# A change to a kernel

A Trainium2 kernel in raw Bass. Each change is traced through the code before it is run; then its result is given, and at the end why.

## The inputs

From the reference program:

~~~python
D_MODEL = 1024
BATCH = 1
SEQ = 1024
DEPTH = 2
DEC_BATCH = 1
DEC_SEQ = 64
PAST_LEN = 128
CHUNK = 64
PLE_DIM = 256
ALPHA = (2 * DEPTH) ** 0.25
BETA = (8 * DEPTH) ** -0.25
NORM_EPS = 1e-5
A_WIDTH = D_MODEL // 2
A_BLOCKS = 8
A_BLOCK_DIM = A_WIDTH // A_BLOCKS
A_CONV = 4
A_C = 8.0
B_HEADS = 4
B_HEAD_DIM = 128
B_WIDTH = B_HEADS * B_HEAD_DIM
B_CONV = 4
C_HEAD_DIM = 64
C_WIDTH = D_MODEL // 2
C_HEADS = C_WIDTH // C_HEAD_DIM
C_DECAY_LORA = 64
C_AAA_LORA = 64
C_GATE_LORA = 128
C_LNX_EPS = 64e-5
C_PROJ = 3 * C_WIDTH + C_DECAY_LORA + C_AAA_LORA + C_GATE_LORA
D_HEADS = 4
D_Q_LORA = 384
D_KV_LORA = 256
D_NOPE = 128
D_ROPE = 64
D_V = 128
D_WIDTH = D_HEADS * D_V
D_PROJ = D_Q_LORA + D_KV_LORA + D_ROPE
MLA_SCALE = (D_NOPE + D_ROPE) ** -0.5
ROPE_THETA = 10000.0
Q_BLOCK = 128
D_FF = 2816
FFN_CONV = 3
IN0 = 2 * A_WIDTH + 4 * B_WIDTH + 2 * B_HEADS
IN1 = C_PROJ + D_PROJ
kernel_name = 'hybrid_streaming_encoder_step'
~~~

The reference program's inputs, by name, type and shape:

~~~text
x_prompt: float32 [1, 1024, 1024]
x_sample: float32 [1, 64, 1024]
state_a_conv: float32 [1, 3, 512]
state_a_h: float32 [1, 512]
state_b_conv: float32 [1, 3, 1536]
state_b_s: float32 [1, 4, 128, 128]
state_c_shift: float32 [1, 1, 1792]
state_c_s: float32 [1, 8, 64, 64]
cache_d_ckv: float32 [1, 128, 256]
cache_d_krope: float32 [1, 128, 64]
state_ffn_conv: float32 [2, 1, 2, 5632]
p_prompt: float32 [2, 1, 1024, 256]
p_sample: float32 [2, 1, 64, 256]
w_in0: float32 [1024, 3080]
a_conv_w: float32 [4, 512]
a_conv_b: float32 [512]
a_w_r: float32 [8, 64, 64]
a_b_r: float32 [512]
a_w_i: float32 [8, 64, 64]
a_b_i: float32 [512]
a_lambda: float32 [512]
b_conv_w: float32 [4, 1536]
b_a_log: float32 [4]
b_dt_bias: float32 [4]
b_norm_g: float32 [128]
w_out0: float32 [1024, 1024]
w_in1: float32 [1024, 2496]
c_mu: float32 [1792]
c_w0: float32 [512]
c_w2: float32 [64, 512]
c_a0: float32 [512]
c_a2: float32 [64, 512]
c_g2: float32 [128, 512]
c_k_k: float32 [512]
c_k_a: float32 [512]
c_r_k: float32 [8, 64]
c_lnx_g: float32 [512]
c_lnx_b: float32 [512]
d_qa_g: float32 [384]
d_w_qb: float32 [384, 768]
d_kva_g: float32 [256]
d_w_kvb: float32 [256, 1024]
w_out1: float32 [1024, 1024]
ln_mix_g: float32 [2, 1024]
ln_mix_b: float32 [2, 1024]
ffn_w_up: float32 [2, 1024, 5632]
ffn_conv_w: float32 [2, 3, 5632]
ffn_conv_b: float32 [2, 5632]
ffn_w_down: float32 [2, 2816, 1024]
ln_ffn_g: float32 [2, 1024]
ln_ffn_b: float32 [2, 1024]
ple_w_gate: float32 [2, 1024, 1024]
ple_b_gate: float32 [2, 1024]
ple_w_proj: float32 [2, 256, 1024]
~~~

## The kernel

This version passes the check below. Parts that the changes do not touch are left out, as marked.

~~~python
def _np():
    import numpy as np
    return np
def column_plan():
    names = [("a_conv_w0", 4), ("a_conv_w1", 4), ("a_conv_w2", 4), ("a_conv_w3", 4)]
    plan, at = {}, 0
    for name, n in [("conv0_w0", 16), ("conv0_w1", 16), ("conv0_w2", 16), ("conv0_w3", 16), ("conv0_b", 16),
                    ("a_b_r", 4), ("a_b_i", 4), ("a_lambda", 4), ("b_norm_g", 1), ("c_mu", 14), ("c_w0", 4), ("c_a0", 4),
                    ("c_k_k", 4), ("c_k_a", 4), ("c_r_k", 4), ("c_lnx_g", 4), ("c_lnx_b", 4), ("d_qa_g", 3), ("d_kva_g", 2)]:
        plan[name] = at
        at += n
    for layer in range(2):
# ... lines 13 to 18 left out
    plan, at = {}, 0
# ... lines 20 to 27 left out
    plan, at = {}, 0
# ... lines 29 to 32 left out
S0, P0, NT = 4, 72, 1096
def lay_out(inp):
    np = _np()
# ... lines 36 to 50 left out
    def full(w):
        for m in range(w.shape[1] // 128):
            units.append(unit(w[:, m * 128:(m + 1) * 128]))
# ... lines 54 to 65 left out
        downs(10)
    def ple(layer):
# ... lines 68 to 74 stand in the diff
    w1 = a["w_in1"]
    full(w1[:, :1792])
    full(w1[:, 1792:2432])
    full(np.concatenate([w1[:, 2432:2496], w1[:, 2432:2496]], 1))
# ... lines 79 to 91 left out
    def col(v):
        return np.asarray(v).reshape(-1, 128).T
# ... lines 94 to 114 left out
    small = np.zeros((128, nsmall), f32)
# ... lines 116 to 126 left out
    swap = np.zeros((128, 128), f32)
    swap[(t // 64) * 64 + (t % 64 + 32) % 64, t] = 1
    sput("half_swap", swap)
    sput("pair_upper", (t[:, None] % 64 <= np.arange(64)[None, :]).astype(f32))
# ... lines 131 to 141 stand in the diff
    sput("hist_conv0", hist.reshape(3, 16, 128).transpose(2, 1, 0))
    sput("h0", a["state_a_h"].reshape(4, 128).T)
# ... lines 144 to 146 left out
    pos = np.zeros(NT, f32)
# ... lines 148 to 167 left out
def gather(r):
    np = _np()
    op, _ = out_plan()
    def rows(v, at, n):
        return np.ascontiguousarray(v[:, :, at:at + n].transpose(2, 1, 0).reshape(1, n, -1))
    def kept(name, tiles, each):
        return r["kept"][:, op[name]:op[name] + tiles * each].reshape(128, tiles, each)
# ... lines 175 to 178 left out
    for at in (3, 0):
        out.append(rows(conv[:, 0:4], at, 3))
    for at in (1, 0):
        out.append(rows(h, at, 1)[0])
    for at in (3, 0):
# ... lines 184 to 186 left out
    for at in (1, 0):
# ... lines 188 to 193 left out
    for at in (2, 0):
        out.append(np.stack([rows(f[:, i * 44:(i + 1) * 44], at, 2) for i in range(2)]))
    return tuple(out)
def build(nc, io, NU):
# ... lines 198 to 202 left out
    ds = bass.ds
    NB, BW = 4, NT // 4
    TILE = NT * 4
    cp, NCOL = column_plan()
    sp_, NSMALL = small_plan()
# ... lines 208 to 212 left out
    with ctx:
        def sb(name, shape, dt=F32):
            return ctx.enter_context(nc.sbuf_tensor(name, shape, dt))
        def sem(name):
            return ctx.enter_context(nc.semaphore(name))
        RAW = sb("RAW", [128, 2, 1024])
        WHI = sb("WHI", [128, 2, 1024], F32R)
        WLO = sb("WLO", [128, 2, 1024], F32R)
# ... lines 221 to 227 stand in the diff
        LAM = sb("LAM", [128, 16])
        KOC = [sb("KOC%d" % p, [128, 4]) for p in range(2)]
        base = -(-nc.sbuf_base // 32) * 32
        SLAB = (nc.sbuf_usable_end - base) // 32 * 32
        PS = ctx.enter_context(nc.psum_tensor("PS", [128, 8, 512], F32))
        def at(name, shape, offset, dt=F32):
            assert offset % 32 == 0
            n = 4
            for x in shape[1:]:
                n *= x
            assert offset + n <= SLAB, (name, offset + n, SLAB)
            return nc.alloc_sbuf_tensor_at(name, shape, dt, offset=base + offset)
        XH = at("XH", [128, 8, NT], 0, F32R)
        XL = at("XL", [128, 8, NT], 8 * TILE, F32R)
        AR = 16 * TILE
# ... lines 243 to 250 stand in the diff
                [4 * TILE + n * SET for n in range(8)] + [12 * TILE + n * SET for n in range(6)]]
        def pair(name, n):
            return [at("%s%d" % (name, p), [128, 4, 128], SETS[p][n]) for p in range(2)]
        KT, QT, VT, DA, DB, EG, LM = [pair(x, n) for n, x in enumerate(("KT", "QT", "VT", "DA", "DB", "EG", "LM"))]
        TA, TT, WW, VB, KO, RR, VN = [pair(x, 7 + n) for n, x in enumerate(("TA", "TT", "WW", "VB", "KO", "RR", "VN"))]
        SP, SS = at("SP", [128, 4, 128], AR + 16 * TILE + 14 * SET), at("SS", [128, 4, 128], AR + 16 * TILE + 15 * SET)
        RN = [at("RN%d" % n, [128, NT], AR + (18 + n) * TILE) for n in range(4)]
# ... lines 258 to 323 left out
        def small(name, n, first=0):
            return SMALL[:, sp_[name] + first:sp_[name] + first + n]
        IDENT, ONES, UPPER = small("identity", 128), small("ones", 128), small("upper", 128)
        def col(name, j=0):
            return COL[:, cp[name] + j:cp[name] + j + 1]
        def col_at(name, j):
            return COL[:, ds(cp[name] + j, 1)]
        BETA = BETA36[:, :].rearrange("p (c h) -> p c h", h=4)
        PSBA = PS[:, 7, 0:72].rearrange("p (c j) -> p c j", j=8)
        def col4(name):
            return COL[:, cp[name]:cp[name] + 4]
        GATE = nc.dram_tensor("gate_rows", [4, 128, NT], F32).ap()
# ... lines 336 to 339 left out
        ZROW = nc.dram_tensor("z_rows", [4, 128, NT], F32).ap()
        params_in, x_in = sem("params_in"), sem("x_in")
        raw_in = [sem("raw_in0"), sem("raw_in1")]
        hi_split, unit_split = sem("hi_split"), sem("unit_split")
        unit_done, part_done = sem("unit_done"), sem("part_done")
        slot_act, slot_dve = sem("slot_act"), sem("slot_dve")
        xh_ready, xl_ready = sem("xh_ready"), sem("xl_ready")
        row_out = [sem("row_out0"), sem("row_out1")]
        conv_done = sem("conv_done")
        dve_step, act_step = sem("dve_step"), sem("act_step")
        ba_done, ba_copied = sem("ba_done"), sem("ba_copied")
        eps_set = sem("eps_set")
        ba_split, g_ready, ba_act, ba_vec = sem("ba_split"), sem("g_ready"), sem("ba_act"), sem("ba_vec")
        rg_done, rg_read, rg_vec, rg_act = sem("rg_done"), sem("rg_read"), sem("rg_vec"), sem("rg_act")
        silu_done, lam_vec, lam_act, gate_in = sem("silu_done"), sem("lam_vec"), sem("lam_act"), sem("gate_in")
# ... lines 355 to 360 stand in the diff
        gdn_act = [sem("gdn_act%d" % p) for p in range(2)]
# ... lines 362 to 387 left out
            "c_ready", "lora_in", "c_state_in", "c_state_set", "c_state_out")]
# ... lines 389 to 394 stand in the diff
        def down_unit(l, g):
            return OUT_UNIT[l] + 8 + 6 * g + 8
        class Stages:
            def __init__(self, *names):
                self.index = {n: k + 1 for k, n in enumerate(names)}
                self.count = len(names)
            def at(self, i, name):
                return i * self.count + self.index[name] + 1
# ... lines 403 to 412 left out
        class Steps:
# ... lines 414 to 421 left out
            def enter(self, i, per, first=0):
                self.n -= first * per
                self.i, self.per, self.start = i, per, self.n
            def leave(self, count):
                assert self.n - self.start == self.per, (self.n - self.start, self.per)
                self.n, self.i = self.start + self.per * count, None
        def banks(slot, width=BW):
            return PS[:, 4 * slot:4 * slot + 4, 0:width]
        def rows(x, width=BW):
            return x.rearrange("p (b n) -> p b n", n=width)
# ... lines 432 to 440 left out
            def at(self, j, name):
                return j[0] * self.count + (self.index[name] + self.count * j[1])
# ... lines 443 to 468 left out
        def is_first(j, p):
            return isinstance(j[0], int) and j == (0, 0) and p == 0
# ... lines 471 to 527 left out
        def matmul_unit(slot, ring, first, nk, hi, lo, width=BW):
            for b in range(NB):
                n, last = 0, None
                for k in range(nk):
                    w = slice(first + k * 128, first + (k + 1) * 128)
                    for wt, r in ((WHI, hi), (WHI, lo), (WLO, hi)):
                        last = nc.tensor.matmul(PS[:, 4 * slot + b, 0:width], wt[:, ring, w],
                                                r[:, k, b * width:(b + 1) * width],
                                                start=n == 0, stop=n == 3 * nk - 1)
                        n += 1
            return last
        @block.sync
        def _(sp):
# ... lines 541 to 595 left out
            sp.dma_start(io["kept"], KEPT[:, :]).then_inc(outs_done, 16)
            sp.wait_ge(outs_done, 16)
        @block.gpsimd
        def _(pool):
# ... lines 600 to 606 stand in the diff
                        pool.wait_ge(raw_in[s], 16 * i + 16)
                        pool.wait_ge(unit_done, 2 * i + s + 1)
                        nc.gpsimd.tensor_tensor(WHI[:, s, :], RAW[:, s, :], ZERO.to_broadcast([128, 1024]), ALU.add)\
                            .then_inc(hi_split, 1)
                        pool.wait_ge(hi_split, 2 * i + s + 1)
                        nc.gpsimd.tensor_tensor(WLO[:, s, :], RAW[:, s, :], WHI[:, s, :], ALU.subtract)\
                          .then_inc(unit_split, 1)
            def norm_low(n):
                for k in range(8):
                    pool.wait_ge(ln_hi, 2 * k + 2 + 16 * n)
                    nc.gpsimd.tensor_tensor(XL[:, k, :], Y[:, k, :], XH[:, k, :], ALU.subtract).then_inc(ln_lo, 1)
            def layer_end(l, last):
                first = OUT_UNIT[l]
                norm_low(2 * l)
                split_units((first + 10) // 2, (first + 76) // 2)
# ... lines 622 to 627 stand in the diff
                    nc.gpsimd.tensor_tensor(LM[p][:, :, :], DB[p][:, :, :], heads_of(level_mask(l)), ALU.mult).then_inc(s, 1)
# ... lines 629 to 631 left out
                elif name == "blocks":
# ... lines 633 to 635 left out
                    nc.gpsimd.tensor_tensor(QT[p][:, :, :], QT[p][:, :, :], EG[p][:, :, :], ALU.mult).then_inc(s, 1)
# ... lines 637 to 642 stand in the diff
            def c_step(name, j, p):
# ... lines 644 to 646 left out
                for h in range(2):
                    last = nc.gpsimd.tensor_tensor(A_B[p][half(h), :, half(h)], ARI[p][half(h), :, 0:64], zeros(h), ALU.add)
# ... lines 649 to 659 left out
            layer_end(1, NU // 2)
# ... lines 661 to 674 stand in the diff
                for k in range(8):
                    for x, w in ((XH, WBAH), (XL, WBAH), (XH, WBAL)):
                        last = nc.tensor.matmul(PS[:, 7, 8 * c:8 * c + 8], x[:, k, t0:t0 + 128],
# ... lines 678 to 704 stand in the diff
                    last = nc.tensor.matmul(PS[:, bank, 128 * h:128 * h + 128], lhs[:, h, :], rhs[:, h, :],
# ... lines 706 to 781 left out
            def up(l, g, unit):
                for t in range(4):
                    pe.wait_ge(unit_split, unit + t + 1)
                    matmul_unit(t % 2, t % 2, 0, 8, XH, XL).then_inc(unit_done, 1)
            def down(l, g, unit, slots=True):
                pe.wait_ge(h_done, g + 2 + 12 * l)
                for m in range(8):
                    if m % 4 == 0:
                        pe.wait_ge(unit_split, unit + m // 4 + 1)
# ... lines 791 to 795 left out
                    last.then_inc(part_done if m % 4 < 3 else unit_done, 1)
# ... lines 797 to 802 stand in the diff
                        pe.wait_ge(out_read, 2 * i + s + 1 + 10 * l)
                        matmul_unit(s, s, 0, 8, XH, XL).then_inc(unit_done, 1)
# ... lines 805 to 807 left out
                for t in range(4):
                    pe.wait_ge(unit_split, first + 8 + t + 1)
                    if t >= 2:
                        pe.wait_ge(up_read, t + 45 * l)
                    matmul_unit(t % 2, t % 2, 0, 8, XH, XL).then_inc(unit_done, 1)
                with pe.Fori(1, 11) as g:
                    for t in range(4):
                        pe.wait_ge(unit_split, 6 * g + first + 6 + t + 1)
                        pe.wait_ge(up_read, 4 * g + t + 45 * l)
                        pe.wait_ge(down_read, 8 * g - 7 + min(t, 1) + 90 * l)
                        matmul_unit(t % 2, t % 2, 0, 8, XH, XL).then_inc(unit_done, 1)
# ... lines 819 to 881 left out
            for j in range(10):
                t0 = P0 + 128 * j if j < 8 else (NT if j == 8 else S0)
# ... lines 884 to 892 left out
            def scores(i, hh, n):
                t0, nq = queries(n)
# ... lines 895 to 906 left out
            def weigh(i, hh, n):
                t0, nq = queries(n)
# ... lines 909 to 1021 left out
            for m in range(5):
# ... lines 1023 to 1028 left out
                if m:
# ... lines 1030 to 1032 left out
                    for n in range(NB):
                        last = nc.tensor.matmul(PS[:, 4 + n, 0:BW], PAIR_ONES, SQC[(m - 1) % 2][:, n * BW:(n + 1) * BW],
                                                start=True, stop=True)
                    last.then_inc(f_var, 1)
            layer_end(1)
# ... lines 1038 to 1132 stand in the diff
                t0 = tile_columns(j, p)
# ... lines 1134 to 1141 stand in the diff
                    nc.scalar.activation(DA[p][:, :, :], DA[p][:, :, :], ACT.Exp)
                    nc.scalar.activation(DB[p][:, :, :], DB[p][:, :, :], ACT.Exp, scale=-1.0)
                    nc.scalar.activation(KOC[p][:, :], KOC[p][:, :], ACT.Exp)
                    nc.scalar.activation(EG[p][:, :, :], per_head(b), ACT.Exp).then_inc(s, 1)
                elif name == "grams":
                    act.wait_ge(s, G_ACT.at(j, "exps"))
                    act.wait_ge(gdn_pe[p], G_PE.at(j, "k_turned"))
                    for h in range(4):
                        last = nc.scalar.activation(KO[p][:, h, :], PS[:, b + 3, 128 * h:128 * h + 128], ACT.Copy,
                                                    scale=KOC[p][:, h:h + 1])
# ... lines 1152 to 1211 left out
            def chunk(l, g, unit, first=False):
                for t in range(4):
# ... lines 1214 to 1219 left out
                    nc.scalar.activation(rows(CB[:, t, :]), banks(t % 2), ACT.Identity, scale=col_at("ffn_w2%d" % l, f),
                                         bias=col_at("ffn_b%d" % l, f)).then_inc(up_read, 1)
# ... lines 1222 to 1426 left out
            def f_ln(m):
# ... lines 1428 to 1432 left out
                nc.scalar.activation(CO[:, m, :], CO[:, m, :], ACT.Identity, scale=col("c_lnx_g", m),
                                     bias=col("c_lnx_b", m)).then_inc(f_act, 1)
                act.wait_ge(f_dve, F_DVE.at(m, "gated") - 1)
                nc.scalar.activation(XH[:, m, :], CO[:, m, :], ACT.Copy).then_inc(f_act, 1)
            for m in range(4):
                act.wait_ge(f_dve, F_DVE.at(m, "centred") - 1)
                nc.scalar.activation(SQC[m % 2][:, :], CO[:, m, :], ACT.Square).then_inc(f_act, 1)
                f_ln(m)
            for n, (out, p, j) in enumerate((("s_c_p", 1, (0, 7)), ("s_c_s", 0, C_SAMPLE))):
                act.wait_ge(c_dve[p], C_DVE.at(j, "m"))
                for h in range(2):
                    act.dma_start(io[out][half(h)], MB[n][half(h), :, half(h)]).then_inc(c_state_out, 16)
# ... lines 1445 to 1449 left out
            act.dma_start(io["y"], Y[:, :, :]).then_inc(y_out, 16)
            act.wait_ge(y_out, 16)
            act.wait_ge(kr_out, 16)
        @block.vector
# ... lines 1454 to 1483 stand in the diff
                                         small("dt_bias", 36).rearrange("p (c h) -> p c h", h=4), ALU.add))
            nc.vector.scalar_tensor_tensor(GTMP[:, 1, :], GTMP[:, 0, :], -1.0, GTMP[:, 0, :], ALU.mult, ALU.max).then_inc(ba_vec, 1)
            dve.wait_ge(ba_act, 4)
# ... lines 1487 to 1528 stand in the diff
                state = SS if sample else SP
# ... lines 1530 to 1558 left out
                elif name[0] == "t":
                    dve.wait_ge(gdn_pe[p], G_PE.at(j, "tt" + name[1]))
                    nc.vector.tensor_tensor(TT[p][:, :, :], TT[p][:, :, :], per_head(b + 2), ALU.subtract).then_inc(s, 1)
                    if name != "t6":
                        dve.wait_ge(gdn_pe[p], G_PE.at(j, "ta" + name[1]))
                        nc.vector.tensor_tensor(TA[p][:, :, :], TA[p][:, :, :], per_head(b + 3), ALU.subtract).then_inc(s, 1)
                    else:
# ... lines 1566 to 1568 left out
                        nc.vector.tensor_tensor(RR[p][:, :, :], RR[p][:, :, :], VB[p][:, :, :], ALU.add).then_inc(s, 1)
                elif name == "carry2":
# ... lines 1571 to 1574 left out
                    nc.vector.tensor_tensor(state[:, :, :], state[:, :, :], per_head(b + 3), ALU.add).then_inc(s, 1)
            run_chunks(dve, g_step, G_FIRST, G_SECOND, G_SAMPLE,
                       lambda i: step.enter(i, 2 * 5, 1), lambda: step.leave(4))
            dve.wait_ge(gdn_act[1], G_ACT.at((0, 3), "out"))
            dve.wait_ge(gdn_act[0], G_ACT.at(G_SAMPLE, "out"))
# ... lines 1580 to 1586 stand in the diff
                dve.wait_ge(o_root, h + 1)
                step(nc.vector.scalar_tensor_tensor(OT[:, h, :], OT[:, h, :], col("b_norm_g"), RN[2 + h % 2][:, :],
# ... lines 1589 to 1593 left out
            def norm(n):
                dve.wait_ge(ln_mean, 1 + n)
                for k in range(8):
                    nc.vector.scalar_tensor_tensor(rows(Y[:, k, :]), banks(0), -1 / 1024, rows(Y[:, k, :]),
                                                   ALU.mult, ALU.add).then_inc(ln_sub, 1)
# ... lines 1599 to 1610 left out
            def convolve(l, g, t):
# ... lines 1612 to 1614 left out
                hist, kept = sp_["hist_ffn"] + 88 * l + 2 * f, op["ffn"] + 176 * l + 4 * f
# ... lines 1616 to 1899 left out
    arrays, io = {}, {}
    for name, v in lay_out(inputs).items():
        arrays["in_" + name] = v
        io[name] = nc.dram_tensor("in_" + name, v.shape, mybir.dt.float32, kind="ExternalInput").ap()
    for name, shape in outputs().items():
        io[name] = nc.dram_tensor("out_" + name, shape, mybir.dt.float32, kind="ExternalOutput").ap()
# ... lines 1906 to 1908 left out
~~~

## The check

Each version is built for the chip and then run in the instruction-level simulator with its race detector on. The run must end, and the outputs must be finite and agree with the reference within bounds. A version can fail by a data race, a semaphore race, a deadlock, NaN or inf, wrong values, a read of memory that it has not written, or a refusal by the build. The simulator fills memory that was never written with NaN and refuses most reads of bytes that still belong to an earlier tile.

## Change 1, to the kernel above

~~~diff
--- before.py
+++ after.py
@@ -68,7 +68,10 @@
         for d in range(2):
             units.append(unit(a["ple_w_proj"][layer][:, d * 512:(d + 1) * 512]))
         full(a["ple_w_gate"][layer])
-    full(a["w_in0"][:, :3072])
+    full(a["w_in0"][:, :2048])
+    for m in range(4):
+        for first in (2048, 2560):
+            full(a["w_in0"][:, first + 128 * m:first + 128 * m + 128])
     full(a["w_out0"])
     ffn(0)
     ple(0)
@@ -131,11 +134,11 @@
     sput("pair_strict", (t[:, None] % 64 < np.arange(64)[None, :]).astype(f32))
     sput("pair_identity", (t[:, None] % 64 == np.arange(64)[None, :]).astype(f32))
     sput("w_beta_alpha", a["w_in0"][:, 3072:3080].reshape(8, 128, 8).transpose(1, 0, 2))
-    w_gates = np.zeros((128, 2, 4, 128), f32)
+    w_gates = np.zeros((128, 4, 2, 128), f32)
     for g, key in enumerate(("a_w_r", "a_w_i")):
         for b in range(8):
             h = (b % 2) * 64
-            w_gates[h:h + 64, g, b // 2, h:h + 64] = a[key][b]
+            w_gates[h:h + 64, b // 2, g, h:h + 64] = a[key][b]
     sput("dt_bias", np.broadcast_to(a["b_dt_bias"], (128, 9, 4)))
     sput("a_log", np.broadcast_to(a["b_a_log"], (128, 9, 4)))
     hist = np.concatenate([a["state_a_conv"][0], a["state_b_conv"][0]], 1)
@@ -221,7 +224,7 @@
         COL = sb("COL", [128, NCOL])
         SMALL = sb("SMALL", [128, NSMALL])
         KEPT = sb("KEPT", [128, NKEPT])
-        EPS = sb("EPS", [128, 4])
+        EPS = sb("EPS", [128, 5])
         WBAH, WBAL = sb("WBAH", [128, 64], F32R), sb("WBAL", [128, 64], F32R)
         BETA36, GTMP, GB = sb("BETA36", [128, 36]), sb("GTMP", [128, 3, 36]), sb("GB", [128, 36])
         GC, EGC, NBEG = sb("GC", [128, 36]), sb("EGC", [128, 36]), sb("NBEG", [128, 36])
@@ -243,8 +246,8 @@
         X32 = at("X32", [128, 8, NT], AR)
         XCQ = at("XCQ", [128, 16, NT], AR)
         U0 = at("U0", [128, 2, NT], AR + 16 * TILE)
-        RGW = at("RGW", [128, 2, 4, 128], AR + 16 * TILE)
         MIX = [at("MIX%d" % n, [128, NT], AR + (18 + n) * TILE) for n in range(5)]
+        RGW = at("RGW", [128, 2, 128], AR + 23 * TILE)
         OT = at("OT", [128, 4, NT], AR)
         SET = 4 * 128 * 4
         SETS = [[AR + 16 * TILE + n * SET for n in range(14)],
@@ -355,6 +358,7 @@
         gates_in, kept_ready = sem("gates_in"), sem("kept_ready")
         outs_done = sem("outs_done")
         sq_ready, norm_sum, norm_root, norm_done = sem("sq_ready"), sem("norm_sum"), sem("norm_root"), sem("norm_done")
+        norm_read, rg_split = sem("norm_read"), sem("rg_split")
         gdn_staged, pad_zeroed, state_in = sem("gdn_staged"), sem("pad_zeroed"), sem("state_in")
         gdn_pe = [sem("gdn_pe%d" % p) for p in range(2)]
         gdn_dve = [sem("gdn_dve%d" % p) for p in range(2)]
@@ -389,6 +393,8 @@
         c_in, c_pe, c_act, c_dve, c_pool = [[sem("%s%d" % (x, p)) for p in range(2)] for x in (
             "c_in", "c_pe", "c_act", "c_dve", "c_pool")]
         x_hi, x_lo, x_out, y_out = sem("x_hi"), sem("x_lo"), sem("x_out"), sem("y_out")
+        def in_unit(u):
+            return u + 3
         OUT_UNIT, OUT_PART = (24, 108 + 26), (0, 72 + 5)
         def up_unit(l, g):
             return OUT_UNIT[l] + 8 + 6 * g - 2
@@ -600,7 +606,7 @@
             ZERO = EPS[:, 3:4]
             def zeros(h):
                 return EPS[half(h), 3:4].unsqueeze(2).to_broadcast([64, 4, 64])
-            pool.wait_ge(eps_set, 4)
+            pool.wait_ge(eps_set, 5)
             def split_units(first, last):
                 with pool.Fori(first, last) as i:
                     for s in range(2):
@@ -622,6 +628,7 @@
                 norm_low(2 * l + 1)
                 split_units((first + 76) // 2, last)
             split_units(0, OUT_UNIT[0] // 2 + 1)
+            SPLIT_STEPS = ["blocks", "w1", "w2", "w3"]
             def g_step(name, j, p):
                 s = gdn_pool[p]
                 def masked(l):
@@ -637,6 +644,14 @@
                 elif name[0] == "w" and name != "w6":
                     pool.wait_ge(gdn_pe[p], G_PE.at(j, name))
                     masked(int(name[1]) + 1)
+                if is_first(j, p) and name in SPLIT_STEPS:
+                    m = SPLIT_STEPS.index(name)
+                    pool.wait_ge(rg_vec, 5)
+                    nc.gpsimd.tensor_tensor(XH[:, m, 4:NT], XCQ[:, m, 4:NT], ZERO.to_broadcast([128, NT - 4]), ALU.add)\
+                      .then_inc(rg_split, 1)
+                    pool.wait_ge(rg_split, 2 * m + 1)
+                    nc.gpsimd.tensor_tensor(XL[:, m, 4:NT], XCQ[:, m, 4:NT], XH[:, m, 4:NT], ALU.subtract)\
+                      .then_inc(rg_split, 1)
             run_chunks(pool, g_step, G_FIRST, G_SECOND, G_SAMPLE)
             split_units(OUT_UNIT[0] // 2 + 1, (OUT_UNIT[0] + 10) // 2)
             layer_end(0, OUT_UNIT[1] // 2 + 1)
@@ -661,14 +676,10 @@
         @block.tensor
         def _(pe):
             pe.sem_inc(unit_done, 2)
+            pe.sem_inc(rg_done, 2)
+            pe.sem_inc(norm_sum, 2)
+            pe.wait_ge(ba_split, 1)
             pe.wait_ge(xl_ready, 8)
-            with pe.Fori(0, 12) as i:
-                for s in range(2):
-                    pe.wait_ge(unit_split, 2 * i + s + 1)
-                    pe.wait_ge(slot_act, 2 * i + s + 1)
-                    matmul_unit(s, s, 0, 8, XH, XL).then_inc(unit_done, 1)
-            pe.wait_ge(slot_act, 26)
-            pe.wait_ge(ba_split, 1)
             for c in range(9):
                 t0 = P0 + 128 * c if c < 8 else S0
                 n = 0
@@ -678,27 +689,52 @@
                                                 w[:, 8 * k:8 * k + 8], start=n == 0, stop=n == 23)
                         n += 1
             last.then_inc(ba_done, 1)
+            def in_units(i):
+                for s in range(2):
+                    pe.wait_ge(unit_split, 2 * i + s + 1)
+                    pe.wait_ge(slot_act, 2 * i + s + 1)
+                    if isinstance(i, int):
+                        pe.wait_ge(ba_act, 1)
+                        pe.wait_ge(ba_vec, 1)
+                    matmul_unit(s, s, 0, 8, XH, XL).then_inc(unit_done, 1)
+            in_units(0)
+            with pe.Fori(1, 2) as i:
+                in_units(i)
             pe.wait_ge(g_ready, 1)
+            pe.wait_ge(slot_act, in_unit(3))
             nc.tensor.matmul(PS[:, 7, 128:164], UPPER, GB[:, :], start=True, stop=True).then_inc(ba_done, 1)
-            pe.wait_ge(gates_in, 16)
-            for m in range(4):
-                if m:
-                    pe.wait_ge(rg_read, 2 * m)
+            pe.wait_ge(ba_copied, 1)
+            with pe.Fori(2, 4) as i:
+                in_units(i)
+            with pe.Fori(4, 8) as i:
+                for s in range(2):
+                    pe.wait_ge(rg_read, 2 * i - 7 + s)
+                    pe.wait_ge(unit_split, 2 * i + s + 1)
+                    pe.wait_ge(slot_act, 2 * i + s + 1)
+                    matmul_unit(s, s, 0, 8, XH, XL).then_inc(unit_done, 1)
+                pe.wait_ge(gates_in, 16 * i - 48)
+                pe.wait_ge(conv_done, 6)
                 for g in range(2):
-                    if g:
-                        pe.wait_ge(ba_copied, 2)
+                    pe.wait_ge(slot_act, in_unit(2 * i + g))
                     for b in range(NB):
-                        last = nc.tensor.matmul(PS[:, 4 * g + b, 0:BW], RGW[:, g, m, :],
-                                                XCQ[:, m, b * BW:(b + 1) * BW], start=True, stop=True)
+                        last = nc.tensor.matmul(PS[:, 4 * g + b, 0:BW], RGW[:, g, :],
+                                                XCQ[:, ds(i - 4, 1), b * BW:(b + 1) * BW].rearrange("p a n -> p (a n)"),
+                                                start=True, stop=True)
                     last.then_inc(rg_done, 1)
-            for j in range(8):
-                pe.wait_ge(sq_ready, j + 1)
-                if j >= 2:
-                    pe.wait_ge(norm_root, j - 1)
-                for b in range(NB):
-                    last = nc.tensor.matmul(PS[:, 4 * (j % 2) + b, 0:BW], ONES, RN[j % 2][:, b * BW:(b + 1) * BW],
-                                            start=True, stop=True)
-                last.then_inc(norm_sum, 1)
+            pe.wait_ge(rg_read, 10)
+            with pe.Fori(8, 12) as i:
+                for s in range(2):
+                    pe.wait_ge(norm_read, 2 * i - 15 + s)
+                    pe.wait_ge(unit_split, 2 * i + s + 1)
+                    pe.wait_ge(slot_act, 2 * i + s + 1)
+                    matmul_unit(s, s, 0, 8, XH, XL).then_inc(unit_done, 1)
+                for s in range(2):
+                    pe.wait_ge(sq_ready, 2 * i - 15 + s)
+                    pe.wait_ge(slot_act, in_unit(2 * i + s))
+                    for b in range(NB):
+                        last = nc.tensor.matmul(PS[:, 4 * s + b, 0:BW], ONES, RN[s][:, b * BW:(b + 1) * BW],
+                                                start=True, stop=True)
+                    last.then_inc(norm_sum, 1)
             pe.wait_ge(norm_root, 8)
             def by_head(bank, lhs, rhs, start=True, stop=True):
                 for h in range(4):
@@ -797,6 +833,8 @@
             def layer_end(l):
                 first = OUT_UNIT[l]
                 pe.wait_ge(mix_ready[l], 4)
+                if l == 0:
+                    pe.wait_ge(rg_split, 8)
                 with pe.Fori(0, 4) as i:
                     for s in range(2):
                         pe.wait_ge(unit_split, first + 2 * i + s + 1)
@@ -1038,95 +1076,104 @@
         @block.scalar
         def _(act):
             step = Steps(act, act_step)
-            def root(j):
-                act.wait_ge(norm_sum, j + 1)
-                if j >= 2:
-                    act.wait_ge(norm_done, j - 1)
-                step(nc.scalar.activation(rows(RN[2 + j % 2][:, :]), banks(j % 2), ACT.Ln, bias=EPS[:, 1:2]))
-                nc.scalar.activation(RN[2 + j % 2][:, :], RN[2 + j % 2][:, :], ACT.Exp, scale=-0.5).then_inc(norm_root, 1)
-            act.wait_ge(eps_set, 4)
-            act.sem_inc(slot_act, 2)
+            act.wait_ge(eps_set, 5)
+            for free in (slot_act, rg_read, norm_read):
+                act.sem_inc(free, 2)
             for s in range(2):
                 act.sem_inc(row_out[s], 16)
             for k in range(8):
                 act.wait_ge(x_in, 128)
                 nc.scalar.activation(XH[:, k, :], X32[:, k, :], ACT.Copy).then_inc(xh_ready, 1)
-            with act.Fori(0, 2) as i:
-                for s in range(2):
-                    act.wait_ge(unit_done, 2 * i + s + 3)
-                    act.wait_ge(row_out[s], 16 * i + 16)
-                    nc.scalar.activation(rows(U0[:, s, :]), banks(s), ACT.Gelu_apprx_tanh).then_inc(slot_act, 1)
-                    act.wait_ge(slot_act, 2 * i + s + 3)
-                    act.dma_start(GATE[ds(2 * i + s, 1), :, :].rearrange("a p n -> p (a n)"), U0[:, s, :])\
-                       .then_inc(row_out[s], 16)
-            act.wait_ge(params_in, 32)
-            for s in range(2):
-                act.wait_ge(row_out[s], 48)
-            with act.Fori(0, 8) as i:
-                for s in range(2):
-                    act.wait_ge(unit_done, 2 * i + s + 7)
-                    act.wait_ge(conv_done, 2 * i + s + 1)
-                    nc.scalar.activation(rows(U0[:, s, :]), banks(s), ACT.Copy)
-                    nc.scalar.activation(rows(XCQ[:, ds(2 * i + s, 1), :].rearrange("p a n -> p (a n)")), banks(s),
-                                         ACT.Identity, scale=col_at("conv0_w3", 2 * i + s),
-                                         bias=col_at("conv0_b", 2 * i + s)).then_inc(slot_act, 1)
-            with act.Fori(0, 2) as i:
-                for s in range(2):
-                    act.wait_ge(unit_done, 2 * i + s + 23)
-                    act.wait_ge(conv_done, 18)
-                    act.wait_ge(row_out[s], 16 * i + 48)
-                    nc.scalar.activation(rows(U0[:, s, :]), banks(s), ACT.Silu).then_inc(slot_act, 1)
-                    act.wait_ge(slot_act, 2 * i + s + 23)
-                    act.dma_start(ZROW[ds(2 * i + s, 1), :, :].rearrange("a p n -> p (a n)"), U0[:, s, :])\
-                       .then_inc(row_out[s], 16)
-            for m in range(4, 16):
-                nc.scalar.activation(XCQ[:, m, 4:NT], XCQ[:, m, 4:NT], ACT.Silu).then_inc(silu_done, 1)
-            for s in range(2):
-                act.wait_ge(row_out[s], 80)
-            act.dma_start(RGW[:, :, :, :], io["w_gates"]).then_inc(gates_in, 16)
             act.wait_ge(ba_done, 1)
             nc.scalar.activation(BETA, PSBA[:, :, 0:4], ACT.Sigmoid).then_inc(ba_act, 1)
             act.wait_ge(ba_vec, 1)
             nc.scalar.activation(GTMP[:, 1, :], GTMP[:, 1, :], ACT.Exp, scale=-1.0).then_inc(ba_act, 1)
             nc.scalar.activation(GTMP[:, 2, :], small("a_log", 36), ACT.Exp).then_inc(ba_act, 1)
+            act.wait_ge(lam_vec, 1)
+            nc.scalar.activation(LAM[:, 4:8], LAM[:, 4:8], ACT.Exp, scale=-1.0).then_inc(lam_act, 1)
             act.wait_ge(ba_act, 2)
             nc.scalar.activation(GTMP[:, 1, :], GTMP[:, 1, :], ACT.Ln, bias=1.0).then_inc(ba_act, 1)
+            act.wait_ge(lam_act, 1)
+            nc.scalar.activation(LAM[:, 4:8], LAM[:, 4:8], ACT.Ln, bias=1.0).then_inc(lam_act, 1)
+            with act.Fori(0, 2) as i:
+                for s in range(2):
+                    act.wait_ge(unit_done, in_unit(2 * i + s))
+                    act.wait_ge(row_out[s], 16 * i + 16)
+                    nc.scalar.activation(rows(U0[:, s, :]), banks(s), ACT.Gelu_apprx_tanh).then_inc(slot_act, 1)
+                    act.wait_ge(slot_act, in_unit(2 * i + s))
+                    act.dma_start(GATE[ds(2 * i + s, 1), :, :].rearrange("a p n -> p (a n)"), U0[:, s, :])\
+                       .then_inc(row_out[s], 16)
             act.wait_ge(ba_done, 2)
             nc.scalar.activation(GC[:, :], PS[:, 7, 128:164], ACT.Copy).then_inc(ba_copied, 1)
             act.wait_ge(ba_copied, 1)
             nc.scalar.activation(EGC[:, :], GC[:, :], ACT.Exp).then_inc(ba_copied, 1)
-            act.wait_ge(lam_vec, 1)
-            nc.scalar.activation(LAM[:, 4:8], LAM[:, 4:8], ACT.Exp, scale=-1.0).then_inc(lam_act, 1)
-            act.wait_ge(lam_act, 1)
-            nc.scalar.activation(LAM[:, 4:8], LAM[:, 4:8], ACT.Ln, bias=1.0).then_inc(lam_act, 1)
-            act.wait_ge(lam_vec, 2)
-            for m in range(4):
-                act.wait_ge(rg_done, 2 * m + 1)
-                if m:
-                    act.wait_ge(rg_vec, 4 * m)
-                    act.wait_ge(gate_in, 16 * m)
-                act.dma_start(MIX[4][:, :], GATE[m]).then_inc(gate_in, 16)
-                nc.scalar.activation(rows(MIX[0][:, :]), banks(0), ACT.Sigmoid, bias=col("a_b_r", m)).then_inc(rg_read, 1)
+            def tap(s, j):
+                nc.scalar.activation(rows(U0[:, s, :]), banks(s), ACT.Copy)
+                nc.scalar.activation(rows(XCQ[:, ds(j, 1), :].rearrange("p a n -> p (a n)")), banks(s), ACT.Identity,
+                                     scale=col_at("conv0_w3", j), bias=col_at("conv0_b", j)).then_inc(slot_act, 1)
+            for s in range(2):
+                act.wait_ge(row_out[s], 48)
+            with act.Fori(0, 2) as i:
+                for s in range(2):
+                    act.wait_ge(unit_done, in_unit(4 + s) + 2 * i)
+                    act.wait_ge(conv_done, 2 * i + s + 1)
+                    tap(s, 2 * i + s)
+            with act.Fori(0, 4) as m:
                 act.wait_ge(rg_done, 2 * m + 2)
-                nc.scalar.activation(rows(MIX[1][:, :]), banks(1), ACT.Sigmoid, bias=col("a_b_i", m)).then_inc(rg_read, 1)
-                act.wait_ge(rg_read, 2 * m + 1)
-                nc.scalar.activation(MIX[2][:, :], MIX[0][:, :], ACT.Exp, scale=LAM[:, 8 + m:9 + m]).then_inc(rg_act, 1)
-                nc.scalar.activation(MIX[3][:, :], MIX[0][:, :], ACT.Tanh, scale=LAM[:, 12 + m:13 + m]).then_inc(rg_act, 1)
-                act.wait_ge(rg_vec, 4 * m + 2)
-                nc.scalar.activation(MIX[3][:, :], MIX[3][:, :], ACT.Sqrt, scale=2.0).then_inc(rg_act, 1)
-                act.wait_ge(rg_vec, 4 * m + 3)
-                nc.scalar.activation(XH[:, m, 4:NT], MIX[0][:, 4:NT], ACT.Copy).then_inc(xh_ready, 1)
-            act.wait_ge(rg_vec, 16)
-            for j in range(8):
-                act.wait_ge(silu_done, j + 1)
-                if j >= 2:
-                    act.wait_ge(norm_sum, j - 1)
-                nc.scalar.activation(RN[j % 2][:, :], XCQ[:, 4 + j, :], ACT.Square).then_inc(sq_ready, 1)
-                if j:
-                    root(j - 1)
-            root(7)
+                act.dma_start(RGW[:, :, :], io["w_gates"][:, ds(m, 1), :, :].rearrange("p a g n -> p (a g) n"))\
+                   .then_inc(gates_in, 16)
+                for s in range(2):
+                    act.wait_ge(unit_done, in_unit(8 + s) + 2 * m)
+                    act.wait_ge(conv_done, 2 * m + s + 5)
+                    tap(s, 2 * m + s + 4)
+                act.wait_ge(rg_vec, m + 1)
+                act.dma_start(MIX[4][:, :], GATE[ds(m, 1), :, :].rearrange("a p n -> p (a n)")).then_inc(gate_in, 16)
+                for g, bias in enumerate(("a_b_r", "a_b_i")):
+                    act.wait_ge(rg_done, 2 * m + g + 3)
+                    nc.scalar.activation(rows(MIX[g][:, :]), banks(g), ACT.Sigmoid, bias=col_at(bias, m)).then_inc(rg_read, 1)
+                act.wait_ge(rg_read, 2 * m + 3)
+                nc.scalar.activation(MIX[3][:, :], MIX[0][:, :], ACT.Tanh, scale=LAM[:, ds(12 + m, 1)]).then_inc(rg_act, 1)
+                act.wait_ge(rg_act, 6 * m + 1)
+                nc.scalar.activation(MIX[2][:, :], MIX[3][:, :], ACT.Ln, bias=1.0).then_inc(rg_act, 1)
+                act.wait_ge(rg_act, 6 * m + 2)
+                nc.scalar.activation(MIX[3][:, :], MIX[3][:, :], ACT.Ln, bias=EPS[:, 4:5], scale=2.0).then_inc(rg_act, 1)
+                nc.scalar.activation(MIX[2][:, :], MIX[2][:, :], ACT.Exp, scale=-0.5).then_inc(rg_act, 1)
+                act.wait_ge(rg_act, 6 * m + 3)
+                nc.scalar.activation(MIX[3][:, :], MIX[3][:, :], ACT.Exp, scale=0.5).then_inc(rg_act, 1)
+                nc.scalar.activation(MIX[0][:, :], MIX[0][:, :], ACT.Exp, scale=LAM[:, ds(8 + m, 1)]).then_inc(rg_act, 1)
+            act.wait_ge(conv_done, 14)
+            with act.Fori(0, 4) as n:
+                for s in range(2):
+                    x = XCQ[:, ds(4 + 2 * n + s, 1), 4:NT]
+                    nc.scalar.activation(x, x, ACT.Silu).then_inc(silu_done, 1)
+                act.wait_ge(rg_vec, 5)
+                for s in range(2):
+                    act.wait_ge(silu_done, 3 * n + s + 1)
+                    act.wait_ge(norm_sum, 2 * n + s + 1)
+                    nc.scalar.activation(RN[s][:, :], XCQ[:, ds(4 + 2 * n + s, 1), :].rearrange("p a n -> p (a n)"),
+                                         ACT.Square).then_inc(sq_ready, 1)
+                act.wait_ge(unit_done, in_unit(16) + 2 * n)
+                act.wait_ge(conv_done, n + 14)
+                tap(0, 12 + n)
+                act.wait_ge(unit_done, in_unit(17) + 2 * n)
+                act.wait_ge(row_out[1], 16 * n + 48)
+                nc.scalar.activation(rows(U0[:, 1, :]), banks(1), ACT.Silu).then_inc(slot_act, 1)
+                act.wait_ge(slot_act, in_unit(17) + 2 * n)
+                act.dma_start(ZROW[ds(n, 1), :, :].rearrange("a p n -> p (a n)"), U0[:, 1, :]).then_inc(row_out[1], 16)
+                act.wait_ge(conv_done, n + 15)
+                x = XCQ[:, ds(12 + n, 1), 4:NT]
+                nc.scalar.activation(x, x, ACT.Silu).then_inc(silu_done, 1)
+                for s in range(2):
+                    act.wait_ge(norm_sum, 2 * n + s + 3)
+                    act.wait_ge(norm_done, 2 * n + s + 1)
+                    nc.scalar.activation(rows(RN[2 + s][:, :]), banks(s), ACT.Ln, bias=EPS[:, 1:2]).then_inc(norm_read, 1)
+                for s in range(2):
+                    act.wait_ge(norm_read, 2 * n + s + 3)
+                    nc.scalar.activation(RN[2 + s][:, :], RN[2 + s][:, :], ACT.Exp, scale=-0.5).then_inc(norm_root, 1)
+            act.wait_ge(row_out[1], 112)
             act.dma_start(SS[:, :, :], io["s_b"]).then_inc(state_in, 16)
-            act.wait_ge(norm_done, 8)
+            act.wait_ge(norm_done, 10)
+            act.wait_ge(silu_done, 12)
             def g_step(name, j, p):
                 s, b = gdn_act[p], 4 * p
                 n = 64 if is_sample(j, G_SAMPLE) else 128
@@ -1134,8 +1181,8 @@
                 if name == "decays":
                     if not starts_set(j):
                         act.wait_ge(gdn_pe[p], G_PE.before(j))
-                    for first, x in ((8, KT), (4, QT), (12, VT)):
-                        last = nc.scalar.activation(x[p][:, :, 0:n], XCQ[:, first:first + 4, ds(t0, n)], ACT.Copy)
+                    for first, x, scale in ((8, KT, 1.0), (4, QT, 128.0 ** -0.5), (12, VT, 1.0)):
+                        last = nc.scalar.activation(x[p][:, :, 0:n], XCQ[:, first:first + 4, ds(t0, n)], ACT.Copy, scale=scale)
                     last.then_inc(s, 1)
                 elif name == "diffs":
                     act.wait_ge(gdn_dve[p], G_DVE.at(j, "diff"))
@@ -1454,30 +1501,19 @@
         def _(dve):
             step = Steps(dve, dve_step)
             dve.sem_inc(conv_done, 2)
-            for n, e in enumerate((1e-5, 1e-6, 64e-5, 0.0)):
+            dve.sem_inc(rg_vec, 1)
+            dve.sem_inc(norm_done, 2)
+            for n, e in enumerate((1e-5, 1e-6, 64e-5, 0.0, 1e-34)):
                 nc.vector.memset(EPS[:, n:n + 1], e).then_inc(eps_set, 1)
+            dve.wait_ge(params_in, 32)
+            step(nc.vector.tensor_copy(WBAH[:, :], small("w_beta_alpha", 64)))
+            nc.vector.tensor_tensor(WBAL[:, :], small("w_beta_alpha", 64), WBAH[:, :], ALU.subtract).then_inc(ba_split, 1)
+            lam = col4("a_lambda")
+            nc.vector.scalar_tensor_tensor(LAM[:, 4:8], lam, -1.0, lam, ALU.mult, ALU.max).then_inc(lam_vec, 1)
+            step(nc.vector.tensor_scalar(LAM[:, 0:4], lam, -1.0, 0.0, ALU.mult, ALU.max))
             for k in range(8):
                 dve.wait_ge(xh_ready, k + 1)
                 nc.vector.tensor_tensor(XL[:, k, :], X32[:, k, :], XH[:, k, :], ALU.subtract).then_inc(xl_ready, 1)
-            dve.wait_ge(params_in, 32)
-            step(nc.vector.tensor_copy(WBAH[:, :], small("w_beta_alpha", 64)))
-            nc.vector.tensor_tensor(WBAL[:, :], small("w_beta_alpha", 64), WBAH[:, :], ALU.subtract).then_inc(ba_split, 1)
-            with dve.Fori(0, 8) as i:
-                step.enter(i, 10)
-                for s in range(2):
-                    dve.wait_ge(slot_act, 2 * i + s + 7)
-                    step(nc.vector.tensor_copy(U0[:, s, S0 - 3:S0],
-                                               SMALL[:, ds(sp_["hist_conv0"] + 6 * i + 3 * s, 3)]))
-                    kept = op["conv0"] + 12 * i + 6 * s
-                    step(nc.vector.tensor_copy(KEPT[:, ds(kept, 3)], U0[:, s, S0 + 61:S0 + 64]))
-                    step(nc.vector.tensor_copy(KEPT[:, ds(kept + 3, 3)], U0[:, s, NT - 3:NT]))
-                    y = XCQ[:, ds(2 * i + s, 1), 4:NT].rearrange("p a n -> p (a n)")
-                    for j in (1, 2):
-                        step(nc.vector.scalar_tensor_tensor(y, U0[:, s, 4 - j:NT - j], col_at("conv0_w%d" % (3 - j), 2 * i + s),
-                                                            y, ALU.mult, ALU.add))
-                    nc.vector.scalar_tensor_tensor(y, U0[:, s, 1:NT - 3], col_at("conv0_w0", 2 * i + s), y,
-                                                   ALU.mult, ALU.add).then_inc(conv_done, 1)
-            step.leave(8)
             dve.wait_ge(ba_done, 1)
             dve.wait_ge(ba_act, 1)
             step(nc.vector.tensor_tensor(GTMP[:, 0, :].rearrange("p (c h) -> p c h", h=4), PSBA[:, :, 4:8],
@@ -1487,42 +1523,61 @@
             step(nc.vector.scalar_tensor_tensor(GTMP[:, 0, :], GTMP[:, 0, :], 0.0, GTMP[:, 1, :], ALU.max, ALU.add))
             step(nc.vector.scalar_tensor_tensor(GB[:, :], GTMP[:, 0, :], -1.0, GTMP[:, 2, :], ALU.mult, ALU.mult))
             nc.vector.memset(GB[64:128, 32:36], 0.0).then_inc(g_ready, 1)
-            dve.wait_ge(ba_copied, 2)
-            step(nc.vector.scalar_tensor_tensor(NBEG[:, :], EGC[:, :], -1.0, BETA36[:, :], ALU.mult, ALU.mult))
-            lam = col4("a_lambda")
-            nc.vector.scalar_tensor_tensor(LAM[:, 4:8], lam, -1.0, lam, ALU.mult, ALU.max).then_inc(lam_vec, 1)
-            step(nc.vector.tensor_scalar(LAM[:, 0:4], lam, -1.0, 0.0, ALU.mult, ALU.max))
             dve.wait_ge(lam_act, 2)
             step(nc.vector.tensor_tensor(LAM[:, 0:4], LAM[:, 0:4], LAM[:, 4:8], ALU.add))
             step(nc.vector.tensor_scalar(LAM[:, 12:16], LAM[:, 0:4], 8.0, None, ALU.mult))
-            nc.vector.tensor_scalar(LAM[:, 8:12], LAM[:, 0:4], -8.0, None, ALU.mult).then_inc(lam_vec, 1)
-            for m in range(4):
-                dve.wait_ge(rg_read, 2 * m + 2)
-                step(nc.vector.tensor_tensor(MIX[1][:, 4:NT], MIX[1][:, 4:NT], XCQ[:, m, 4:NT], ALU.mult))
-                dve.wait_ge(rg_act, 3 * m + 2)
-                step(nc.vector.tensor_scalar(MIX[0][:, :], MIX[3][:, :], 1.0, None, ALU.add))
-                nc.vector.reciprocal(MIX[0][:, :], MIX[0][:, :]).then_inc(rg_vec, 1)
-                dve.wait_ge(rg_vec, 4 * m + 1)
-                step(nc.vector.tensor_tensor(MIX[3][:, :], MIX[3][:, :], MIX[0][:, :], ALU.mult))
-                nc.vector.tensor_scalar(MIX[3][:, :], MIX[3][:, :], 1e-34, None, ALU.max).then_inc(rg_vec, 1)
-                dve.wait_ge(rg_act, 3 * m + 3)
+            step(nc.vector.tensor_scalar(LAM[:, 8:12], LAM[:, 0:4], -8.0, None, ALU.mult))
+            def convolve0(s, j, read):
+                dve.wait_ge(slot_act, read)
+                step(nc.vector.tensor_copy(U0[:, s, S0 - 3:S0], SMALL[:, ds(sp_["hist_conv0"] + 3 * j, 3)]))
+                step(nc.vector.tensor_copy(KEPT[:, ds(op["conv0"] + 6 * j, 3)], U0[:, s, S0 + 61:S0 + 64]))
+                step(nc.vector.tensor_copy(KEPT[:, ds(op["conv0"] + 3 + 6 * j, 3)], U0[:, s, NT - 3:NT]))
+                y = XCQ[:, ds(j, 1), 4:NT].rearrange("p a n -> p (a n)")
+                for k in (1, 2):
+                    step(nc.vector.scalar_tensor_tensor(y, U0[:, s, 4 - k:NT - k], col_at("conv0_w%d" % (3 - k), j),
+                                                        y, ALU.mult, ALU.add))
+                nc.vector.scalar_tensor_tensor(y, U0[:, s, 1:NT - 3], col_at("conv0_w0", j), y,
+                                               ALU.mult, ALU.add).then_inc(conv_done, 1)
+            with dve.Fori(0, 2) as i:
+                step.enter(i, 2 * 5)
+                for s in range(2):
+                    convolve0(s, 2 * i + s, in_unit(4 + s) + 2 * i)
+            step.leave(2)
+            dve.wait_ge(ba_copied, 2)
+            step(nc.vector.scalar_tensor_tensor(NBEG[:, :], EGC[:, :], -1.0, BETA36[:, :], ALU.mult, ALU.mult))
+            with dve.Fori(0, 4) as m:
+                step.enter(m, 2 * 5 + 9)
+                for s in range(2):
+                    convolve0(s, 2 * m + s + 4, in_unit(8 + s) + 2 * m)
+                dve.wait_ge(rg_read, 2 * m + 4)
+                step(nc.vector.tensor_tensor(MIX[1][:, 4:NT], MIX[1][:, 4:NT],
+                                             XCQ[:, ds(m, 1), 4:NT].rearrange("p a n -> p (a n)"), ALU.mult))
+                step(nc.vector.tensor_copy(LAM[:, 0:1], SMALL[:, ds(sp_["h0"] + m, 1)]))
+                dve.wait_ge(rg_act, 6 * m + 4)
+                step(nc.vector.tensor_tensor(MIX[1][:, 4:NT], MIX[1][:, 4:NT], MIX[2][:, 4:NT], ALU.mult))
+                dve.wait_ge(rg_act, 6 * m + 5)
                 step(nc.vector.tensor_tensor(MIX[1][:, 4:NT], MIX[1][:, 4:NT], MIX[3][:, 4:NT], ALU.mult))
-                step(nc.vector.tensor_tensor_scan(MIX[0][:, S0:S0 + 64], MIX[2][:, S0:S0 + 64], MIX[1][:, S0:S0 + 64],
-                                                  small("h0", 1, m), ALU.mult, ALU.add))
-                step(nc.vector.tensor_tensor_scan(MIX[0][:, P0:NT], MIX[2][:, P0:NT], MIX[1][:, P0:NT], 0.0,
+                dve.wait_ge(rg_act, 6 * m + 6)
+                step(nc.vector.tensor_tensor_scan(MIX[2][:, S0:S0 + 64], MIX[0][:, S0:S0 + 64], MIX[1][:, S0:S0 + 64],
+                                                  LAM[:, 0:1], ALU.mult, ALU.add))
+                step(nc.vector.tensor_tensor_scan(MIX[2][:, P0:NT], MIX[0][:, P0:NT], MIX[1][:, P0:NT], 0.0,
                                                   ALU.mult, ALU.add))
                 for n, c in enumerate((S0 + 63, NT - 1)):
-                    step(nc.vector.tensor_copy(KEPT[:, op["h"] + 2 * m + n:op["h"] + 2 * m + n + 1], MIX[0][:, c:c + 1]))
-                step(nc.vector.memset(MIX[0][:, S0 + 64:P0], 0.0))
+                    step(nc.vector.tensor_copy(KEPT[:, ds(op["h"] + n + 2 * m, 1)], MIX[2][:, c:c + 1]))
+                step(nc.vector.memset(MIX[2][:, S0 + 64:P0], 0.0))
                 dve.wait_ge(gate_in, 16 * m + 16)
-                nc.vector.tensor_tensor(MIX[0][:, 4:NT], MIX[0][:, 4:NT], MIX[4][:, 4:NT], ALU.mult).then_inc(rg_vec, 1)
-                dve.wait_ge(xh_ready, 8 + m + 1)
-                nc.vector.tensor_tensor(XL[:, m, 4:NT], MIX[0][:, 4:NT], XH[:, m, 4:NT], ALU.subtract).then_inc(rg_vec, 1)
-            for j in range(8):
-                dve.wait_ge(norm_root, j + 1)
-                x = XCQ[:, 4 + j, 4:NT]
-                nc.vector.scalar_tensor_tensor(x, x, 128.0 ** -0.5 if j < 4 else 1.0, RN[2 + j % 2][:, 4:NT],
-                                               ALU.mult, ALU.mult).then_inc(norm_done, 1)
+                nc.vector.tensor_tensor(XCQ[:, ds(m, 1), 4:NT].rearrange("p a n -> p (a n)"), MIX[2][:, 4:NT],
+                                        MIX[4][:, 4:NT], ALU.mult).then_inc(rg_vec, 1)
+            step.leave(4)
+            with dve.Fori(0, 4) as n:
+                step.enter(n, 5)
+                convolve0(0, 12 + n, in_unit(16) + 2 * n)
+                for s in range(2):
+                    dve.wait_ge(norm_root, 2 * n + s + 1)
+                    x = XCQ[:, ds(4 + 2 * n + s, 1), 4:NT].rearrange("p a n -> p (a n)")
+                    nc.vector.tensor_tensor(x, x, RN[2 + s][:, 4:NT], ALU.mult).then_inc(norm_done, 1)
+            step.leave(4)
+            dve.wait_ge(row_out[1], 112)
             step(nc.vector.memset(SP[:, :, :], 0.0))
             def g_step(name, j, p):
                 s, b, sample = gdn_dve[p], 4 * p, is_sample(j, G_SAMPLE)
@@ -1580,7 +1635,7 @@
             nc.vector.memset(OT[:, :, 0:S0], 0.0)
             nc.vector.memset(OT[:, :, S0 + 64:P0], 0.0).then_inc(o_zeroed, 1)
             def o_lo(h):
-                dve.wait_ge(xh_ready, 12 + h + 1)
+                dve.wait_ge(xh_ready, 8 + h + 1)
                 nc.vector.tensor_tensor(XL[:, 4 + h, :], OT[:, h, :], XH[:, 4 + h, :], ALU.subtract).then_inc(mix_ready[0], 1)
             dve.wait_ge(z_in, 16)
             for h in range(4):
~~~

### Trace

**Step 1, the hunks in order.**
- Unit list: columns 2048–3071 are interleaved. Units 0–3 are the gate, 4–15 conv tiles 0–11, 16+2m is v tile 12+m, and 17+2m is z tile m.
- `w_gates` goes from (128,2,4,128) to (128,4,2,128).
- `EPS` gains column 4.
- `RGW` becomes [128,2,128] at AR+23·TILE.
- New semaphores `norm_read` and `rg_split`, and a helper `in_unit(u)=u+3`.
- Pool: waits for eps_set 5, and splits XCQ rows 0–3 into XH/XL during the first chunk.
- PE: beta/alpha matmuls come first. Gate matmuls and norm sums are folded into the unit loops, banks 0–3 and 4–7. `layer_end` waits for rg_split 8.
- ACT: the same stages are refolded. Sqrt becomes Ln/Exp, and the q scale moves into `decays`.
- DVE: params and lambda come first, then `convolve0`, the gate scan and the norm multiply in loops. `o_lo` waits from 8.

**Step 2, unit counters.** `unit_done` and `slot_act` both start at 2 and gain one per unit, so unit u finished or was read at u+3, which is `in_unit(u)`. Both end at 26, as before. Before unit 2i+s, PE waits for slot_act 2i+s+1, meaning unit 2i+s−2 was read. Row order follows the weights: the tap uses 2m+s+4 for unit 8+2m+s, and 12+n for unit 16+2n. The columns agree.

**Step 3, the start and bank 7.** ACT lost `act.wait_ge(params_in, 32)`. Does it read SMALL or COL unordered? Its first such read follows `ba_done` 1. PE raises that after `ba_split`, and DVE raises that after params_in 32, so the order carries over. DVE reads PSBA only after ba_act 1, so ACT and DVE do not meet in bank 7. Unit 1 rewrites bank 7 only after `ba_act` 1 and `ba_vec` 1. The UPPER matmul waits for `in_unit(3)` (unit 3, slot 1, has been read), and unit 4 onwards waits for ba_copied 1. Cycle? ACT's beta chain needs DVE, which needs XL, which needs XH; ACT issues XH first. g_ready needs ba_act 4, raised before ACT's gate loop. No cycle.

**Step 4, U0 and convolution.** `row_out[s]` starts at 16 and the gate loop takes it to 48; ACT waits for 48 before the first tap. `conv_done` starts at 2, and tile j may overwrite U0 when tile j−2 is done, which is conv_done j+1. First loop: 2i+s+1=j+1. Second: 2m+s+5=j+1. Tile 12 waits for 14, so every tile through 11 is done; tile 12+n waits for n+14, so tile 11+n is done. z in U0[1] waits for 16n+48 and ends at 112. `row_out[0]` stays at 48, and the printed late waits name only index 1. Whether lines 541–595 wait on it cannot be seen.

**Step 5, the gate loop.** `rg_done` starts at 2. ACT's RGW DMA m waits for 2m+2: 2, 4, 6, 8, so earlier reads of RGW are done. PE waits for gates_in 16i−48: 16, 32, 48, 64. PE needs conv_done 6, which is tiles 0–3. Banks: at i=4 rg_read is awaited at 1 and 2 (initial value 2), at i=5 at 3 and 4, and at i=7 at 7 and 8; each is the sigmoid that emptied that slot. Before gate matmul g, `in_unit(2*i + g)` says the tap read those banks. rg_read ends at 10, as awaited. ACT issues RGW before its taps, so PE is not starved.

**Step 6, MIX hazards.** `rg_vec` starts at 1 and DVE adds one per trip. ACT's wait for m+1 guards MIX[4], and the same wait covers the sigmoid rewrite of MIX[0] and MIX[1]. The six `rg_act` increments are tanh, Ln(1+t) into MIX[2], Ln(2t) into MIX[3], Exp MIX[2], Exp MIX[3], Exp MIX[0]. DVE waits for 6m+4, +5 and +6 in the order it uses them. LAM[8:16] is written before convolutions that PE, and through it ACT, waits for. LAM[:, 0:1] carries h0 in bytes ACT does not read. Arithmetic: 1−a² = 2t/(1+t), so the two half-power exponentials give its root. The floor of 1e-34 keeps the logarithm finite.

**Step 7, step counts.** `convolve0` has five steps. The gate trip adds nine: product, h0 copy, two products, two scans, two copies, memset. That gives 19, the declared 2*5+9. The other loops declare 10 and 5, which also fit.

**Step 8, norm loop.** RN shares bytes with MIX[0..3]; ACT waits for rg_vec 5 before the first Square. silu_done grows by 3 per trip, and 3n+s+1 selects the tile just finished. norm_sum 2n+s+1 (initial 2) frees RN[s], and 2n+s+3 gives the new sum. norm_done 2n+s+1 frees RN[2+s], ending at 10. PE's norm_read 2i−15+s is 1, 2 first and 7, 8 last. Can ACT waiting on unit 16 block PE? PE's unit 16 needs only earlier reads and splits. Its sums need Squares already issued. The loop moves.

**Step 9, memory.** TILE=4384, SET=2048. RGW occupies AR+100832 to 101856, inside SS's old end at 102912. It meets SP and SS, both written only after the last gate reads are ordered by rg_read and rg_done. Set 0 reuses U0; DVE and ACT wait for row_out[1] 112. EPS grows by four bytes.

**Step 10, Pool's split.** rg_vec 5 alone comes while units 16–23 still read XH. Is the write early? It follows the chunk's `blocks` work, which multiplies QT; ACT made QT after waiting for the last unit_done and norm_done 10. Rows 0–3 do not meet set 1, at tiles 4 and 12. OT overlaps XCQ rows 0–3, so chunk output must follow the split. Pool's masks for w4 and w5 come after it in the same queue, each Q7 core takes its share in order, and t6 and the output depend on them; a second-set chunk needs the carried state. Rows 4–7 of XH are ACT's. `layer_end` waits for rg_split 8. The 2m+1 waits need `blocks` to precede w1, whose list is left out; the branch order agrees.

**Step 11, mix readiness.** xh_ready now gets eight increments plus the four OT rows, so 8+h+1 fits. The q factor is applied once, at QT, no longer in the norm multiply. For the matmul over `ds(i - 4, 1)`, the shape is [128,274], under a bank.

**Step 12, weighing.** No printed line yields a fault. The riskiest access is Pool's write into XH rows 0–3, closed by the chunk dependency in front of it, with the reading side closed by `pe.wait_ge(rg_split, 8)`. What remains is unseen lines: the stage order and sync's waits. A pass is forecast.

Verdict before the run: it passes the check (chance of passing: 82 in 100).

### Result

The version passed the check.

## Why change 1 passed

A near version failed with a data race:

~~~text
RaceCondition: Single-core race (core 0)
WRITE(DA0_67) without proper synchronization with prior op READ(U0_53) that updates row_out1 to 112, but this WRITE only waited on row_out1 >= 96. The prior op is SDMA packets on HWDGE queue of Activation (qActDynamicHW) engines 0,1,2,3,4,5,6,7,8,9,10,11,12,13,14,15 (#15 on engine 0).
[cut]
~~~

From that version to this one:

~~~diff
--- before.py
+++ after.py
@@ -1182,6 +1182,6 @@
                     if not starts_set(j):
                         act.wait_ge(gdn_pe[p], G_PE.before(j))
-                    for first, x in ((8, KT), (4, QT), (12, VT)):
-                        last = nc.scalar.activation(x[p][:, :, 0:n], XCQ[:, first:first + 4, ds(t0, n)], ACT.Copy)
+                    for first, x, scale in ((8, KT, 1.0), (4, QT, 128.0 ** -0.5), (12, VT, 1.0)):
+                        last = nc.scalar.activation(x[p][:, :, 0:n], XCQ[:, first:first + 4, ds(t0, n)], ACT.Copy, scale=scale)
                     last.then_inc(s, 1)
                 elif name == "diffs":
@@ -1578,4 +1578,5 @@
                     nc.vector.tensor_tensor(x, x, RN[2 + s][:, 4:NT], ALU.mult).then_inc(norm_done, 1)
             step.leave(4)
+            dve.wait_ge(row_out[1], 112)
             step(nc.vector.memset(SP[:, :, :], 0.0))
             def g_step(name, j, p):
~~~

The place where the near version broke is the reuse of U0. `U0` sits at `AR + 16 * TILE`, so `U0[:, 1, :]` covers bytes 4384 to 8768 past that point. `DA0`, the fourth buffer of the first set, covers 6144 to 8192, inside it. ACT's last DMA of `U0[:, 1, :]` into `ZROW` raises `row_out[1]` to 112: 16 initially, 32 from the gate rows, 64 from the z rows.

ACT waits for 112 before `act.dma_start(SS[:, :, :], io["s_b"])`. That does not hold DVE, which can run ahead into the chunk. `dve.wait_ge(row_out[1], 112)`, before the SP memset, holds every later DVE write, because the wait stands ahead of them in DVE's own stream.

The near version lacks that line. The message names a write of DA0 ordered only behind 96, against the DMA's read of U0 that completes at 112. The writer is likely DVE's "diff" step, which ACT waits for before its Exp on DA. The 96 likely arrives through ACT's last in-loop wait, 16·3+48. The deciding rule is the message's, and the DMA skill page agrees: only the full completion count shows that the transfer has finished. The near version's missing q scale is a separate difference; its effect alone is not run.

On a chip. No chip run of this version is shown, and a pass in the simulator leaves that open.

The trace in hindsight. Step 9 decided it: "Set 0 reuses U0; DVE and ACT wait for row_out[1] 112" names the very overlap and both waits, though step 12 ranked Pool's XH write as riskier. Recounted: 23·4384 = 100832, the old SS end is 102912, the gate trip takes 10+9 = 19 steps, `norm_done` ends at 10. Step 4's doubt about unseen waits on `row_out` and step 10's order of the left-out stages are settled by the pass, for the simulator only. Steps 10 and 11 leaned on left-out lines for the carried state, the Pool stage list and the OT rows.

To carry over. When a staging buffer drained by DMA shares bytes with later work buffers, check that every engine writing those buffers is itself ordered behind the DMA's full final count; a wait on the engine that issued the DMA does not hold another engine.
